# A change to a kernel

A Trainium2 kernel in Tile. Each change is traced through the code before it is run; then its result is given, and at the end why.

## The inputs

From the reference program:

~~~python
D_MODEL = 1024
BATCH = 1
SEQ = 2048
DEPTH = 2
N_A_LAYERS = DEPTH // 2
N_B_LAYERS = DEPTH - N_A_LAYERS
SSM_EXPAND = 2
D_INNER = SSM_EXPAND * D_MODEL
SSM_HEAD_DIM = 64
SSM_HEADS = D_INNER // SSM_HEAD_DIM
SSM_GROUPS = 4
SSM_STATE = 128
CONV_WIDTH = 4
CHUNK = 256
CONV_DIM = D_INNER + 2 * SSM_GROUPS * SSM_STATE
SSM_IN_DIM = D_INNER + CONV_DIM + SSM_HEADS
MLA_HEADS = 16
QK_NOPE = 64
QK_ROPE = 32
V_HEAD = 64
Q_LORA = 384
KV_LORA = 256
ROPE_BASE = 10000.0
Q_BLOCK = 128
MLA_IN_DIM = Q_LORA + MLA_HEADS * V_HEAD
EPS = 1e-6
kernel_name = "yoco_mamba2_mla_hybrid"
~~~

The reference program's inputs, by name, type and shape:

~~~text
x: float32 [1, 2048, 1024]
positions: int32 [1, 2048]
g_pre: float32 [2, 1024]
ssm_w_in: float32 [1, 1024, 5152]
ssm_conv_w: float32 [1, 4, 3072]
ssm_conv_b: float32 [1, 3072]
ssm_dt_bias: float32 [1, 32]
ssm_A_log: float32 [1, 32]
ssm_D: float32 [1, 32]
ssm_g_out: float32 [1, 2048]
ssm_w_out: float32 [1, 2048, 1024]
kv_g_in: float32 [1024]
kv_w_down: float32 [1024, 288]
kv_g_latent: float32 [256]
kv_w_up: float32 [256, 2048]
mla_w_in: float32 [1, 1024, 1408]
mla_g_q: float32 [1, 384]
mla_w_uq: float32 [1, 384, 1536]
mla_w_out: float32 [1, 1024, 1024]
g_final: float32 [1024]
~~~

## The kernel

This version passes the check below. Parts that the changes do not touch are left out, as marked.

~~~python
from contextlib import ExitStack, nullcontext
from itertools import zip_longest
import numpy as np
import concourse.bass as bass
import concourse.tile as tile
from concourse import mybir
from concourse._compat import with_exitstack
F32 = mybir.dt.float32
F32R = mybir.dt.float32r
BF16 = mybir.dt.bfloat16
F16 = mybir.dt.float16
I32 = mybir.dt.int32
AF = mybir.ActivationFunctionType
ALU = mybir.AluOpType
AX = mybir.AxisListType
PSUM = bass.MemoryType.PSUM
DRAM = bass.MemoryType.DRAM
P = 128
T = 2048
D = 1024
DI = 2048
G = 4
H = 32
NH = 16
EPS = 1e-6
TB = 512
NB = T // TB
KD = D // P
NEG = -1.0e30
WRAW = 5
WSP = 5
AHEAD = 10
UPS = (0, 1, 2, 3, 6, 4, 5)
SZ = 4
EV0 = ['big', 'Xp', 'big', 'Sp', 'wsp']
EV1 = ['big', 'yT', 'Xp', 'big', 'Sp']
HELD = 3
READY = 6
ROOM = 1600, 500, 250
TURN = 3
MSCALE = 64.0
LN16 = 2.772588722239781
MAGIC = 12582912.0
XSCALE = 1024.0
CSCALE = 2048.0
TINY = 2.0 ** -100
TWO_PI = 6.283185307179586
PI_LO = 3.1415925
INV = [
    1.0, 0.5623413324356079, 0.3162277638912201, 0.17782793939113617,
    0.10000000149011612, 0.05623413249850273, 0.03162277489900589, 0.017782794311642647,
    0.009999999776482582, 0.005623413249850273, 0.003162277629598975, 0.0017782794311642647,
    0.0010000000474974513, 0.000562341301701963, 0.0003162277571391314, 0.00017782794020604342,
]
PACKED = (("ident", P), ("triu", P), ("mask", P), ("g0", KD), ("go", 16), ("cw", 96), ("cb", 24),
          ("g1", KD), ("gk", KD), ("gkl", 2), ("gqs", 3), ("inv", 1),
          ("dtb", H), ("ea", H), ("Dsk", H))
PACK = sum(n for _, n in PACKED)
C1, C2, C3 = 6.28125, 1.93500518798828125e-3, 3.01991598196e-7
class Net:
    def __init__(self, tc, a):
        self.tc, self.nc, self.a = tc, tc.nc, a
        self.n = 0
        self.late = ["y", "Xd", "st0", "st1", "y", "Xd", "st2", "st3"]
    def name(self, s):
        self.n += 1
        return f"{s}_{self.n}"
    def t(self, pool, tag, shape, dt=F32, bufs=None):
        return pool.tile(shape, dt, name=self.name(tag), tag=tag, bufs=bufs)
    def mm3(self, out, l_hi, l_lo, r_hi, r_lo, start, stop):
        mm = self.nc.tensor.matmul
        mm(out, l_hi, r_hi, start=start, stop=False)
        mm(out, l_hi, r_lo, start=False, stop=False)
        mm(out, l_lo, r_hi, start=False, stop=stop)
    def sweep(self, nk, banks, weights, product, evacuate):
        ni, w = len(banks), {}
        order = [(k, i) for i in range(ni) for k in (0, 1)]
        order += [(k, i) for k in range(2, nk - 2) for i in range(ni)]
        order += [(k, i) for i in range(ni) for k in (nk - 2, nk - 1)]
        for n, (k, i) in enumerate(order):
            if k not in w:
                w[k] = weights(k)
# ... lines 83 to 87 left out
    def split(self, hi, lo, src, scale=None):
        nc = self.nc
        if scale is None:
            nc.scalar.activation(hi, src, AF.Copy)
            nc.vector.tensor_tensor(lo, src, hi.bitcast(F32), ALU.subtract)
        else:
            nc.scalar.activation(hi, src, AF.Copy, scale=scale)
            nc.vector.scalar_tensor_tensor(lo, src, scale, hi.bitcast(F32), ALU.mult, ALU.subtract)
    def pair16(self, hi, lo, src, scale=1.0):
        self.nc.scalar.activation(hi, src, AF.Copy, scale=scale)
        self.nc.vector.scalar_tensor_tensor(lo, src, scale, hi, ALU.mult, ALU.subtract)
    def kept(self, d, k, made, last):
        if k not in made:
            with self.tc.high_priority(AHEAD):
                c = min(2, last - k)
                u = self.t(self.wp, "wsp", [P, c, 2, d.shape[3]], F16, bufs=WSP)
                self.nc.sync.dma_start(u, d[k:k + c].rearrange("k p s c -> p k s c"))
            for j in range(c):
                made[k + j] = u[:, j, 0], u[:, j, 1]
        return made[k]
    def kept_late(self, d):
        with self.tc.high_priority(AHEAD):
            tag = self.late[0]
            self.late = self.late[1:] + self.late[:1]
            u = self.t(self.sp, tag, [P, 2, TB], F16, bufs=1 if tag[:2] == "st" else 2)
            self.nc.sync.dma_start(u, d)
        return u[:, 0], u[:, 1]
    def powers(self, ss, n, up, down):
        v = self.nc.vector
        ps = self.t(self.pp, "tr", [P, TB], bufs=4)
        self.nc.tensor.matmul(ps[:, :n], self.ones, ss, start=True, stop=True)
        x = self.t(self.sm, "pwx", [P, 4])[:, :n]
        v.tensor_scalar(x, ps[:, :n], 1e-30, None, ALU.max)
        e, f = (self.t(self.sm, f"pw{i}", [P, 4], I32)[:, :n] for i in range(2))
        v.tensor_scalar(e, x.bitcast(I32), 23, None, ALU.logical_shift_right)
# ... lines 123 to 128 left out
    def w_in(self, kind, g, k):
        w = self.a["ssm_w_in"][k * P:(k + 1) * P]
        if kind == 0:
            return w[:, DI + DI:DI + DI + 1024].rearrange("p (n q c) -> p n q c", n=2, q=G)[:, :, g, :]
        c0 = (2 - kind) * DI + g * 512
        return w[:, c0:c0 + 512]
    def scan(self, g, kinds, place, hold=False, early=0):
        nc = self.nc
        ss = self.t(self.sm, "ss", [P, 3, 4], bufs=2)
        todo = [(kind, i, 4 if kind == 0 else 2) for kind in kinds for i in range(2 if kind == 0 else 4)]
        def fetch(kind, i, per):
            x, n = place(kind), D // per
            for j in range(per):
                d = x[:, j * n:(j + 1) * n]
                nc.sync.dma_start(d.rearrange("p (n c) -> p n c", n=2) if kind == 0 else d,
                                  self.w_in(kind, g, per * i + j))
                if hold:
                    self.held[kind, g, per * i + j] = d
            return x
        ready = []
        for m, (kind, i, per) in enumerate(todo):
            while len(ready) < min(m + 1 + early, len(todo)):
                ready.append(fetch(*todo[len(ready)]))
            junk = self.t(self.sp, "yt", [P, D], BF16, bufs=2)
            nc.scalar.activation(junk, ready[m], AF.Square, accum_out=ss[:, kind, i:i + 1])
            if i == KD // per - 1:
                if kind == 0:
# ... lines 156 to 165 left out
    def settle(self):
        for d, u in self.owed:
            self.nc.sync.dma_start(d, u)
        self.owed = []
    def wpair(self, b, kind, g, k, w):
        if k in w:
            return w.pop(k)
        nc, n = self.nc, 256 if kind == 0 else 512
        with self.tc.high_priority(AHEAD):
            u = self.t(self.wp, "wsp", [P, 2, 2, n], F16, bufs=WSP)
            d = self.wi_d[kind][g, k // 2]
            if b == 0:
                raws = []
                for j in range(2):
                    raw = self.held.pop((kind, g, k + j), None)
                    if raw is None:
                        raw = self.t(self.wp, "wraw", [P, TB], bufs=WRAW)[:, :n]
                        nc.sync.dma_start(raw.rearrange("p (n c) -> p n c", n=2) if kind == 0 else raw,
                                          self.w_in(kind, g, k + j))
                    raws.append(raw)
                self.settle()
                for j, raw in enumerate(raws):
                    self.pair16(u[:, j, 0], u[:, j, 1], raw, self.up[:, g, kind:kind + 1])
                self.owed.append((d, u))
            else:
                self.settle()
# ... lines 192 to 194 left out
    def rsqrt(self, pool, ms, n):
# ... lines 196 to 202 left out
        for _ in range(3):
# ... lines 204 to 210 left out
        return y
    def rows_rms(self, tiles, junk, width):
        nc = self.nc
        ms = self.t(self.sm, "ms", [P, 4])
        for i, (x, j) in enumerate(zip(tiles, junk)):
            nc.scalar.activation(j, x, AF.Square, scale=float(width) ** -0.5,
                                 accum_out=ms[:, i:i + 1])
        return self.rsqrt(self.sm, ms[:, :len(tiles)], len(tiles))
    def transposed(self, tiles, k, tag="tr"):
        ps = self.t(self.pp, tag, [P, TB], bufs=4)
        for i, x in enumerate(tiles):
            self.nc.tensor.transpose(ps[:, i * P:(i + 1) * P], x[:, k * P:(k + 1) * P], self.ident)
        return ps
    def constants(self, cp):
        nc, a = self.nc, self.a
        self.pack = cp.tile([P, PACK], F32, name="pack")
        self.idb = cp.tile([P, P], BF16, name="idb")
        self.mk = cp.tile([P, P], BF16, name="mk")
        at = 0
        for name, n in PACKED:
            setattr(self, name, self.pack[:, at:at + n])
            at += n
    def layer_constants(self, cp):
# ... lines 234 to 238 left out
        self.ones_r = cp.tile([P, P], F32R, name="ones")
        self.ones = self.ones_r.bitcast(F32)
        nc.vector.memset(self.ones, 1.0)
        self.halo = cp.tile([P, 24, 3], F32, name="halo")
        nc.vector.memset(self.halo, 0.0)
        self.halfpi = cp.tile([P, 1], F32, name="halfpi")
        nc.vector.memset(self.halfpi, TWO_PI / 4)
        self.wdt = cp.tile([P, KD, 2, H], F16, name="wdt")
        self.up, self.down = (cp.tile([P, G, 3], F32, name=n) for n in ("up", "down"))
        self.half = cp.tile([P, G], F32, name="half")
        self.xdown = cp.tile([P, 1], F32, name="xdown")
        self.gou, self.wod = (cp.tile([P, n], F32, name=m) for m, n in (("gou", 16), ("wod", G)))
        self.ku = cp.tile([P, 1], F32, name="ku")
        self.gains = cp.tile([P, 2 * KD + 2 + 3 + 2], F32, name="gains")
        at = 0
# ... lines 254 to 256 left out
        self.mdown = cp.tile([P, 5], F32, name="mdown")
        self.kdown, self.qdown, self.ddown, self.gdown, self.ghalf = (self.mdown[:, i:i + 1] for i in range(5))
        self.dtdown = cp.tile([P, 1], F32, name="dtdown")
        ss = self.t(self.sm, "ss", [P, 3, 4], bufs=2)[:, 0, :2]
        junk = self.t(self.sp, "yt", [P, D], BF16, bufs=2)
# ... lines 262 to 275 left out
    def layers(self):
        with ExitStack() as ctx:
            tc = self.tc
            early = ExitStack()
            self.hh = early.enter_context(tc.tile_pool(name="hh", bufs=8, side="right"))
            self.wp = ctx.enter_context(tc.tile_pool(name="wp", bufs=4))
            self.sp = ctx.enter_context(tc.tile_pool(name="sp", bufs=2))
            cp = ctx.enter_context(tc.tile_pool(name="fc", bufs=1))
            self.fd = ctx.enter_context(tc.tile_pool(name="fd", bufs=2, space=DRAM))
            self.mamba(cp)
            self.mla(early)
# ... lines 287 to 289 left out
        self.xn, self.xT, self.dtv, self.conv, self.sz, self.yT, self.rr, self.hs = {}, {}, {}, {}, {}, {}, {}, {}
# ... lines 291 to 293 left out
        self.held, self.owed = {}, []
        first = [self.t(self.sp, "big", [P, D], bufs=2) for _ in range(2)]
        first += [self.t(self.hh, "hs", [P, D], bufs=4) for _ in range(4)]
        first += [self.t(self.sp, "yT", [P, D], bufs=4) for _ in range(4)]
        def later(kind):
            return self.t(self.hh, "hx", [P, D], bufs=4)
        def together(*parts):
            for group in zip_longest(*parts):
                yield
        def beneath(part, *others):
            for _ in part:
                for other in others:
                    next(other, None)
                yield
        def behind(part, n):
            for _ in range(n):
                yield
            yield from part
# ... lines 312 to 318 left out
        def thinned(part, n):
            for m, _ in enumerate(part):
                yield
                if m % n == n - 1:
                    yield
# ... lines 324 to 364 left out
    def second_weights(self):
# ... lines 366 to 368 left out
        def make(todo):
            raws = []
            for m, (src, gain, d) in enumerate(todo):
# ... lines 372 to 381 left out
                yield
        def rows(w, k, c0, n):
            return w[k * P:(k + 1) * P, c0:c0 + n]
        w_in = a["mla_w_in"]
# ... lines 386 to 435 left out
    def second_powers(self):
        nc, v, a = self.nc, self.nc.vector, self.a
        ss, first = self.t(self.sm, "hs", [P, 53], bufs=1), (0, 4, 13, 21, 45)
        def rows(w, k, c0, n):
            return w[k * P:(k + 1) * P, c0:c0 + n]
        pieces = [(rows(a["kv_w_up"], k, c * TB, TB), self.gkl[:, k:k + 1], ((0, 0, TB),))
# ... lines 442 to 448 left out
        at, raws = list(first), []
# ... lines 450 to 470 left out
        ps = self.t(self.pp, "tr", [P, TB], bufs=4)
# ... lines 472 to 482 left out
        for gain, made, i in ((self.gkl, self.gklu, 0), (self.gqs, self.gqu, 1), (self.gk, self.gku, 2),
                              (self.g1, self.g1u, 3)):
# ... lines 485 to 505 left out
    def prep(self, b, gain=None, tag="tr", each=4):
        xs = self.xn.pop(b)
        self.xT[b] = []
        for k in range(KD):
            ps = self.transposed(xs, k, tag)
            u = self.t(self.xq, "xT", [P, 2, TB], F16, bufs=8)
            self.pair16(u[:, 0, :], u[:, 1, :], ps, XSCALE if gain is None else gain[:, k:k + 1])
            self.xT[b].append(u)
            if k % each == each - 1:
                yield
    def xbc(self, b, g):
        nc, xT = self.nc, self.xT[b]
        outs = []
        for kind, chans, tag, bufs in ((0, [16 + g, 20 + g], "BC", 4), (1, [4 * g + j for j in range(4)], "xs", 8)):
            banks, made = [self.t(self.pp, "mm", [P, TB], bufs=4) for _ in chans], {}
            def weights(k):
                return self.wpair(b, kind, g, k, made)
            def product(bank, k, i, w, start, stop):
                s = slice(i * P, (i + 1) * P)
                self.mm3(bank, w[0][:, s], w[1][:, s], xT[k][:, 0, :], xT[k][:, 1, :], start, stop)
            def evacuate(bank, i):
                ch = chans[i]
                raw = self.t(self.sp, "craw", [P, TB + 3], bufs=3)
# ... lines 529 to 542 left out
    def zgate(self, b, g):
        nc, xT = self.nc, self.xT[b]
        banks, out, made = [self.t(self.pp, "mm", [P, TB], bufs=4) for _ in range(4)], [], {}
        def weights(k):
            return self.wpair(b, 2, g, k, made)
        def product(bank, k, i, w, start, stop):
            s = slice(i * P, (i + 1) * P)
            self.mm3(bank, xT[k][:, 0, s], xT[k][:, 1, s], *w, start, stop)
        def evacuate(bank, i):
            sz = self.t(self.sp, "sz", [P, TB], bufs=SZ)
            nc.scalar.activation(sz, bank, AF.Tanh, scale=self.half[:, g:g + 1])
            nc.vector.scalar_tensor_tensor(sz, sz, 1.0, bank, ALU.add, ALU.mult)
            out.append(sz)
        yield from self.sweep(KD, banks, weights, product, evacuate)
        self.sz[b, g] = out
    def rows_out(self, g, n, j):
        r0 = g * 512 + j * P
        return self.a["ssm_w_out"][r0:r0 + P, n * TB:(n + 1) * TB]
    def out_power(self, g):
# ... lines 562 to 576 left out
        yield
    def w_out(self, b, g, n, j, made):
        if j in made:
            return made.pop(j)
# ... lines 581 to 603 left out
    def outp(self, b, g):
# ... lines 605 to 610 left out
        for n in range(2):
            banks = [self.t(self.pp, "mm", [P, TB], bufs=4) for _ in range(4)]
            made = {}
            def weights(j):
                return self.w_out(b, g, n, j, made)
            def product(bank, j, i, w, start, stop):
                self.mm3(bank, yT[i][:, 0, j, :], yT[i][:, 1, j, :], *w, start, stop)
            def evacuate(bank, i):
                hv = hs[i][:, n * 512:(n + 1) * 512]
                nc.vector.scalar_tensor_tensor(hv, bank, rr[:, i:i + 1], hv, ALU.mult, ALU.add)
# ... lines 621 to 624 left out
    def steps(self, b):
        nc, v, xT = self.nc, self.nc.vector, self.xT[b]
        ps = self.t(self.pp, "tr", [P, TB], bufs=4)
# ... lines 628 to 634 left out
        ps = self.t(self.pp, "tr", [P, TB], bufs=4)
# ... lines 636 to 640 left out
        def tmp(tag):
            return self.t(self.sp, tag, [P, P])
        def b4(x):
            return x.unsqueeze(1).to_broadcast([P, 4, H])
        def v4(x):
            return x.rearrange("p (c h) -> p c h", c=4)
# ... lines 647 to 649 left out
        nc.scalar.activation(e, e, AF.Exp, scale=-1.0)
# ... lines 651 to 662 left out
        ps = self.t(self.pp, "tr", [P, TB], bufs=4)
# ... lines 664 to 668 left out
        nc.scalar.activation(ecum, cum, AF.Exp, scale=-1.0)
        nc.scalar.activation(dec, ps[:, P:2 * P], AF.Exp, scale=-1.0)
        v.tensor_tensor(wend, ps[:, P:2 * P], cum, ALU.subtract)
        nc.scalar.activation(wend, wend, AF.Exp, scale=-1.0)
        v.tensor_tensor(wend, wend, dt, ALU.mult)
        v.tensor_copy(cT, ps[:, 2 * P:3 * P])
        d = self.fd.tile([P, P], F32, name=self.name("cumT"), tag="cumT")
# ... lines 676 to 678 left out
    def ssd(self, b, g):
# ... lines 680 to 685 left out
        def v8(x):
            return x.rearrange("p (h d) -> p h d", h=8)
        def pair(tag, n, bufs):
            return self.t(self.sp, tag, [P, 2, n], F32R, bufs=bufs)
        def halves(u, x):
            act(u[:, 0], x, AF.Copy)
            nc.gpsimd.tensor_tensor(u[:, 1], x, u[:, 0].bitcast(F32), ALU.subtract)
            return u
        def turn(y):
            ps = self.t(self.pp, "tr", [P, TB], bufs=4)
            for j in range(4):
                nc.tensor.transpose(ps[:, j * P:(j + 1) * P], y[:, j * P:(j + 1) * P], self.ident)
            u = self.t(self.sp, "yT", [P, 2, 4, P], F16 if b else F32R, bufs=4)
            (self.pair16 if b else self.split)(u[:, 0], u[:, 1], ps.rearrange("p (j t) -> p j t", j=4))
            self.yT[b, g].append(u)
# ... lines 701 to 703 left out
        for c in range(4):
            s = slice(c * P, (c + 1) * P)
            h0 = c * H + g * 8
            def heads(x):
                return x[:, h0:h0 + 8].unsqueeze(2).to_broadcast([P, 8, 64])
            first = b == 0 and c == 0
            last = b == NB - 1 and c == 3
            def between():
                pi = self.t(self.pp, "tr", [P, TB], bufs=4)
                self.mm3(pi, Ct[:, 0], Ct[:, 1], old[:, 0], old[:, 1], True, True)
                t = self.t(self.sp, "yt", [P, TB], bufs=2)
                v.tensor_tensor(v8(t), v8(pi), heads(ecum), ALU.mult)
                return t
            E = self.t(self.sp, "big", [P, D], bufs=2).rearrange("p (h t) -> p h t", h=8)
# ... lines 718 to 726 left out
            CB = self.t(self.sp, "CB", [P, P], bufs=2)
# ... lines 728 to 802 left out
    def ev(self, dt=F32R):
        self.evs = self.evs[1:] + self.evs[:1]
        tag = self.evs[0]
        if tag == "wsp":
            return self.t(self.wp, tag, [P, 2, TB], dt, bufs=WSP)
        bufs = {"big": 2, "yT": 4}.get(tag, 1)
        return self.t(self.sp, tag, [P, 2, TB], dt, bufs=bufs)
    def mla(self, early):
        def go(part, n=99):
            for _ in range(n):
                if next(part, self) is self:
                    break
        for b in range(NB):
# ... lines 816 to 847 left out
            go(after)
            self.xT.pop(NB + b)
            if b == NB - 2:
                early.close()
                self.open_heads()
    def rope_tables(self, b):
# ... lines 854 to 862 left out
        for c in (C1, C2, C3):
            v.scalar_tensor_tensor(ang, k, -c, ang, ALU.mult, ALU.add)
        v.tensor_scalar(ang, ang, PI_LO, -PI_LO, ALU.min, ALU.max)
        cos = self.t(self.sp, "sz", [P, TB], bufs=4)
        v.scalar_tensor_tensor(cos, ang, -1.0, ang, ALU.mult, ALU.max)
        nc.scalar.activation(cos, cos, AF.Sin, scale=-1.0, bias=self.halfpi)
        nc.scalar.activation(ang, ang, AF.Sin)
        return cos, ang
    def rope(self, p1, p2, cos, sin, d1, d2, n, t0, scale=1.0):
        nc, v = self.nc, self.nc.vector
        for pa, fa, pb, fb, op, d in ((p1, cos, p2, sin, ALU.subtract, d1), (p1, sin, p2, cos, ALU.add, d2)):
            x = self.t(self.sp, "cacc", [P, TB], bufs=2)
            y = self.t(self.sp, "craw", [P, TB], bufs=3)
            v.tensor_tensor(x[:n], pa[:n], fa[:n], ALU.mult)
            v.tensor_tensor(y[:n], pb[:n], fb[:n], ALU.mult)
            v.tensor_tensor(x[:n], x[:n], y[:n], op)
            u = self.ev(F16)
            self.pair16(u[:n, 0, :], u[:n, 1, :], x[:n], scale)
            nc.gpsimd.dma_start(d[:, :, t0:t0 + TB], u[:n])
    def token_gemm(self, xT, w, width, tag):
        banks = [self.t(self.pp, tag, [P, TB], bufs=4) for _ in range(4)]
        for k in range(KD):
            u = w(k)
            for i in range(4):
                s = slice(i * P, (i + 1) * P)
                self.mm3(banks[i][:, :width], xT[k][:, 0, s], xT[k][:, 1, s],
                         u[0][:, :width], u[1][:, :width], k == 0, k == KD - 1)
        return banks
    def latent(self, banks, width, total, down):
        nc = self.nc
        raw = [self.t(self.sp, "xs", [P, TB], bufs=8) for _ in range(4)]
        for i in range(4):
            nc.scalar.activation(raw[i][:, :total], banks[i][:, :total], AF.Copy, scale=down)
        nrm = [x[:, :width] for x in raw]
        r = self.rows_rms(nrm, [self.t(self.sp, "yt", [P, D], BF16, bufs=2)[:, :width] for _ in raw], width)
        for i in range(4):
            nc.vector.tensor_scalar(nrm[i], nrm[i], r[:, i:i + 1], None, ALU.mult)
        return nrm, raw
    def turned(self, nrm, scale, tag):
        out = []
        for k in range(nrm[0].shape[1] // P):
            ps = self.transposed(nrm, k)
            u = self.t(self.sp, tag, [P, 2, TB], F16, bufs=4)
            self.pair16(u[:, 0], u[:, 1], ps, scale)
            out.append((u[:, 0], u[:, 1]))
        return out
    def mla_kv_down(self, b, tables):
        nc, made = self.nc, {}
        banks = self.token_gemm(self.xT[NB + b], lambda k: self.kept(self.wd_d, k, made, KD), 288, "mm")
        nrm, raw = self.latent(banks, 256, 288, self.ddown)
        yield
        self.cT = self.turned(nrm, CSCALE, "BC")
        pk = []
        for j in range(2):
            ps = self.t(self.pp, "tr", [P, TB], bufs=4)
            for i in range(4):
                nc.tensor.transpose(ps[0:16, i * P:(i + 1) * P], raw[i][:, 256 + 16 * j:272 + 16 * j], self.ident)
            pk.append(ps)
        self.rope(pk[0], pk[1], *tables, self.kr_d[0:16], self.kr_d[16:32], 16, b * TB, self.ku[:16])
    def mla_cq(self, b):
        made = {}
        banks = self.token_gemm(self.xT[NB + b], lambda k: self.kept(self.wq_d, k, made, KD), 384, "tr")
        nrm, _ = self.latent(banks, 384, 384, self.gdown)
        yield
        self.qT += self.turned(nrm, XSCALE, "yT")
    def mla_gate(self, b, n):
        nc, v, xT, t0, made = self.nc, self.nc.vector, self.xT[NB + b], b * TB, {}
        banks = [self.t(self.pp, "mm" if n == 0 else "tr", [P, TB], bufs=4) for _ in range(4)]
        def weights(k):
            return self.kept_late(self.wg_d[n][k]) if b + n else self.kept(self.wg_d[n], k, made, KD)
        def product(bank, k, i, w, start, stop):
            s = slice(i * P, (i + 1) * P)
            self.mm3(bank, w[0][:, s], w[1][:, s], xT[k][:, 0, :], xT[k][:, 1, :], start, stop)
        def evacuate(bank, i):
            sz = self.t(self.sp, "xs", [P, TB], bufs=8)
            nc.scalar.activation(sz, bank, AF.Tanh, scale=self.ghalf)
            v.scalar_tensor_tensor(sz, sz, 1.0, bank, ALU.add, ALU.mult)
            r0 = n * 512 + i * P
            (nc.sync if b == NB - 1 else nc.gpsimd).dma_start(self.gate_d[r0:r0 + P, t0:t0 + TB], sz)
        yield from self.sweep(KD, banks, weights, product, evacuate)
    def mla_up(self, b, tables):
        nc, cT, t0 = self.nc, self.cT, b * TB
        def bank(tag):
            return self.t(self.pp, tag, [P, TB], bufs=4)
        def chan(xT, u, i, tag):
            ps, s = bank(tag), slice(i * P, (i + 1) * P)
            for k, x in enumerate(xT):
                self.mm3(ps, u[k][0][:, s], u[k][1][:, s], x[0], x[1], k == 0, k == len(xT) - 1)
            return ps
        def out(ps, d, scale):
            u = self.ev(F16)
            self.pair16(u[:, 0, :], u[:, 1, :], ps, scale)
            nc.gpsimd.dma_start(d[:, :, t0:t0 + TB], u)
        def groups():
            for n in UPS:
                made, nk = {}, 2 if n < 4 else 3
                yield n, [self.kept(self.wu_d[n], k, made, nk) for k in range(nk)]
        todo = groups()
        ahead = next(todo)
        while ahead:
            (n, w), ahead = ahead, next(todo, None)
            qT = self.qT
            for i in range(2 if n == 6 else 4):
# ... lines 966 to 968 left out
                elif n < 4:
                    ps, s = bank("tr"), slice(i * P, (i + 1) * P)
                    for k in range(2):
                        self.mm3(ps, cT[k][0][:, s], cT[k][1][:, s], *w[k], k == 0, k == 1)
                    u = self.ev(F16).rearrange("p a b -> p (a b)")
                    uv = u.rearrange("p (h s d) -> p h s d", h=8, s=2)
                    self.pair16(uv[:, :, 1, :], uv[:, :, 0, :], ps.rearrange("p (h d) -> p h d", h=8), 2.0 ** -15)
                    c0 = (n - 2) * 1024
                    nc.gpsimd.dma_start(self.v_d[t0 + i * P:t0 + (i + 1) * P, c0:c0 + 1024], u)
                elif n < 6:
                    out(chan(qT, w, i, "mm"), self.qn_d[r0:r0 + P], self.qdown)
                else:
                    self.rope(chan(qT, w, i, "mm"), chan(qT, w, i + 2, "mm"), *tables, self.q1_d[i * P:(i + 1) * P],
                              self.q2_d[i * P:(i + 1) * P], P, t0, self.qdown)
                yield
    def open_heads(self):
        nc = self.nc
        self.tail = ExitStack()
        self.hp = self.tail.enter_context(
            self.tc.tile_pool(name="hp", bufs=2, side="right", reuse_waits="tile"))
        kv = [self.t(self.hp, f"K{i}", [P, 4 * T], F16, bufs=1) for i in range(2)]
        self.keys = [u[0:98, 0:2 * T].rearrange("p (s t) -> p s t", s=2) for u in kv]
        self.vals = [u[:, 2 * T:2 * T + T // P * 130].rearrange("p (k d) -> p k d", d=130) for u in kv]
        self.quer = {}
        for i in range(2):
            nc.gpsimd.memset(self.keys[i][96:98, 0, :], MSCALE)
            nc.gpsimd.memset(self.vals[i][:, :, 128:130], 2.0 ** -14)
        self.load_k(0, 0, NB - 1)
    def load_vq(self):
        self.load_k(0, NB - 1, NB)
        self.load_q(0, 0)
        self.load_v(0)
        self.load_q(0, 1)
    def load_k(self, h, lo, hi):
        nc, ts, K = self.nc, slice(lo * TB, hi * TB), self.keys[h % 2]
        nc.sync.dma_start(K[0:64, :, ts], self.kn_d[h * 64:(h + 1) * 64, :, ts])
        nc.sync.dma_start(K[64:96, :, ts], self.kr_d[:, :, ts])
    def load_v(self, h):
        V = self.vals[h % 2]
        self.nc.sync.dma_start(V[:, :, 0:128], self.v_d[:, h * P:(h + 1) * P].rearrange("(k p) d -> p k d", p=P))
    def load_q(self, h, n):
        nc, ts = self.nc, slice(n * TB, (n + 1) * TB)
        Q = self.quer[h, n] = self.t(self.xq, "xT", [98, 2, TB], F16, bufs=8)
        nc.sync.dma_start(Q[0:64], self.qn_d[h * 64:(h + 1) * 64, :, ts])
        nc.sync.dma_start(Q[64:80], self.q1_d[h * 16:(h + 1) * 16, :, ts])
        nc.sync.dma_start(Q[80:96], self.q2_d[h * 16:(h + 1) * 16, :, ts])
    def load_wo(self, k):
        raw = self.t(self.wo, "wr", [P, 2, TB], bufs=4)
        self.nc.sync.dma_start(raw.rearrange("p n c -> p (n c)"), self.a["mla_w_out"][k * P:(k + 1) * P, :])
        self.wraw.append(raw)
    def attention(self):
        with ExitStack() as ctx:
            self.wo = self.tail.enter_context(self.tc.tile_pool(name="wo", bufs=1, side="right", reuse_waits="tile"))
            self.wraw = []
            sp = ctx.enter_context(self.tc.tile_pool(name="asp", bufs=2, reuse_waits="tile"))
            self.ap = ctx.enter_context(self.tc.tile_pool(name="ap", bufs=2, space=PSUM, reuse_waits="tile"))
            with self.tc.manual_schedule(engines={mybir.EngineType.PE}):
                self.heads(sp)
    def heads(self, sp):
        nc, v, act, mm = self.nc, self.nc.vector, self.nc.scalar.activation, self.nc.tensor.matmul
        keys, vals, quer = self.keys, self.vals, self.quer
        turned = [self.t(sp, f"nm{i}", [P, 32], F16, bufs=1) for i in range(3)]
        ln16 = self.t(sp, "ln16", [P, 1], bufs=1)
        nc.gpsimd.memset(ln16, LN16)
        for u in turned:
            nc.gpsimd.memset(u, 0.0)
        fence = self.t(sp, "fence", [P, 2 * TB + P], BF16, bufs=1)
        nc.gpsimd.memset(fence[:, :2 * TB], 0.0)
        nc.gpsimd.tensor_copy(fence[:, 2 * TB:], self.mk)
        def cuts(kv):
            first = kv if kv <= 2 * TB else TB if kv <= 3 * TB else 2 * TB
            return [(0, first)] + ([(first, kv - first)] if kv > first else [])
        jobs = [(h, qb) for h in range(NH) for qb in range(NB)]
        chunks, ends, cols = [], [], [0]
        for n, (h, qb) in enumerate(jobs):
            for j in range(4):
                parts = cuts(qb * TB + (j + 1) * P)
                for i, (c0, w) in enumerate(parts):
                    chunks.append((n, j, i, c0, w, i == len(parts) - 1))
                    cols.append(cols[-1] + w + P)
            ends.append(len(chunks))
        duos = [(n, kb) for n, (h, qb) in enumerate(jobs) for kb in range(0, 4 * qb + 4, 2)]
        due = [cols[ends[duos[min(i + (READY if i > 8 else 3), len(duos) - 1)][0]]] for i in range(len(duos))]
        for i in range(len(duos) - 2, -1, -1):
            n, kb = duos[i + 1]
            left = kb - 4 * jobs[n][1]
            due[i] = max(due[i], due[i + 1] - (ROOM[0] if left < 0 else ROOM[1 + left // 2]))
        peak, outs, pairs = {}, {}, {}
        def bank():
            return self.t(self.ap, "s", [P, 2, TB], bufs=3)
        def maxima(n, j, i, c0, w, last):
            h, qb = jobs[n]
            if (j, i) == (0, 0):
                peak[n] = self.t(sp, "mx", [P, 2, 4], bufs=4)
                if n + 2 < len(jobs):
                    self.load_q(*jobs[n + 2])
            Q, K, qs = quer[h, qb], keys[h % 2], slice(j * P, (j + 1) * P)
            s = bank().rearrange("p a b -> p (a b)")
            for at in range(0, w, TB):
                c = min(TB, w - at)
                mm(s[:, at:at + c], Q[0:96, 0, qs], K[0:96, 0, c0 + at:c0 + at + c], start=True, stop=True)
            at = 2 * TB + P - w if last else 0
            junk = self.t(sp, "junk", [P, 2 * TB], BF16, bufs=1)
            v.tensor_tensor_reduce(junk[:, :w], s[:, :w], fence[:, at:at + w], -1.0 / MSCALE,
                                   peak[n][:, i - 1, j:j + 1] if i else 3.0e38, ALU.add, ALU.min,
                                   accum_out=peak[n][:, i, j:j + 1])
            if last and j == 3:
                e = peak.pop(n)[:, i]
                u = turned[n % 3]
                act(u[:, 0:4], e, AF.Copy)
                nc.gpsimd.tensor_tensor(u[:, 4:8], e, u[:, 0:4], ALU.subtract)
                r = self.t(sp, "rT", [P, 32], F16, bufs=2)
                v.transpose(r, u)
                nc.sync.dma_start(self.m_d[n], r)
                rows = self.m_d[n].rearrange("(g r) q -> r g q", r=32)
                for k in range(2):
                    nc.sync.dma_start(quer[h, qb][96 + k:97 + k, 0, :].rearrange("p (j g q) -> p j g q", j=4, q=32),
                                      rows[4 * k:4 * k + 4].unsqueeze(0))
        def scores(n, kb):
            h, qb = jobs[n]
            Q, K, s = quer[h, qb], keys[h % 2], bank()
            ja, jb = max(kb - 4 * qb, 0), max(kb + 1 - 4 * qb, 0)
            at, end = ja * P, 2 * TB - jb * P
            for b, j in enumerate((ja, jb)):
                ks, c = slice((kb + b) * P, (kb + b + 1) * P), slice(j * P, TB)
                o = s[:, 1, 0:TB - j * P] if b else s[:, 0, c]
                mm(o, K[0:98, 0, ks], Q[0:98, 0, c], start=True, stop=False)
                mm(o, K[0:96, 0, ks], Q[0:96, 1, c], start=False, stop=False)
                mm(o, K[0:96, 1, ks], Q[0:96, 0, c], start=False, stop=kb < 4 * qb)
                if kb >= 4 * qb:
                    mm(o[:, 0:P], self.mk, self.idb, start=False, stop=True)
            s = s.rearrange("p a b -> p (a b)")[:, at:end]
            x = self.t(sp, "x", [P, 2 * TB], bufs=3)
            act(x[:, at:end], s, AF.Exp, bias=ln16)
            u = self.t(sp, "PTs", [P, 2, 2 * TB], F16, bufs=HELD + 2)
            act(u[:, 0, at:end], x[:, at:end], AF.Copy)
            if kb < 4 * qb:
                lows(u, x, at, end, nc.gpsimd)
            else:
                fresh.append((u, x, at, end, v))
            return u
        def lows(u, x, at, end, engine):
            cut = [at, TB, end] if engine is nc.gpsimd else [at, end]
            for a, b in zip(cut, cut[1:]):
                engine.tensor_tensor(u[:, 1, a:b], x[:, a:b], u[:, 0, a:b], ALU.subtract)
        def values(n, kb, u):
            h, qb = jobs[n]
            V = vals[h % 2]
            if kb == 0:
                outs[n] = self.t(self.ap, "o", [P, 4, P], bufs=2)
            for b in range(2):
                k = kb + b
                jj = max(k - 4 * qb, 0)
                for j in range(jj, 4):
                    o = outs[n][:, j]
                    at = TB + (j - jj) * P if b else j * P
                    hi, lo = u[:, 0, at:at + P], u[:, 1, at:at + P]
                    mm(o[:, 0:64], hi, V[:, k, 0:64], start=k == 0 and j == 0, stop=False, skip_group_check=True)
                    mm(o[:, 0:65], hi, V[:, k, 64:129], start=False, stop=False, skip_group_check=True)
                    mm(o[:, 0:65], lo, V[:, k, 64:129], start=False, stop=k == 4 * qb + j, skip_group_check=True)
            if kb == 4 * qb + 2:
                finish(n)
            if kb == 4 * NB - 2 and h + 2 < NH:
                self.load_k(h + 2, 0, NB)
                self.load_v(h + 2)
        def finish(n):
            h, qb = jobs[n]
            O = outs.pop(n)
            ri = self.t(sp, "ri", [P, 4], bufs=2)
            v.reciprocal(ri, O[:, :, 64])
            if (h // 2, qb) not in pairs:
                pairs[h // 2, qb] = self.t(sp, "Op", [P, 4, 2, 64], bufs=6)
            v.tensor_tensor(pairs[h // 2, qb][:, :, h % 2, :], O[:, :, 0:64],
                            ri.unsqueeze(2).to_broadcast([P, 4, 64]), ALU.mult)
            if h % 2:
                later.append((step[0] + TURN, lambda: store(h, qb)))
        def store(h, qb):
            op = pairs.pop((h // 2, qb))
            ps = bank()[:, 0]
            for j in range(4):
                nc.tensor.transpose(ps[:, j * P:(j + 1) * P], op[:, j].rearrange("p h d -> p (h d)"), self.ident)
            o = self.t(sp, "Os", [P, TB], bufs=2)
            act(o, ps, AF.Copy)
            r0 = (h // 2) * P
            done = nc.sync.dma_start(self.o_d[r0:r0 + P, qb * TB:(qb + 1) * TB], o)
            if h == NH - 3:
                with self.tc.issue_after(done.ins):
                    self.load_wo(qb)
        step, later, held, fresh, made = [0], [], [], [], 0
        self.load_k(1, 0, NB)
        self.load_v(1)
        def waiting():
            for at, f in list(later):
                if at <= step[0]:
                    later.remove((at, f))
                    f()
        for i, (n, kb) in enumerate(duos):
            step[0] = i
            while cols[made] < due[i]:
                maxima(*chunks[made])
                made += 1
            waiting()
            if fresh:
                lows(*fresh.pop())
            held.append((n, kb, scores(n, kb)))
            if len(held) > HELD:
                values(*held.pop(0))
        lows(*fresh.pop())
        while held:
            step[0] += 1
            values(*held.pop(0))
            waiting()
        while later:
            step[0] += 1
            waiting()
    def back(self):
        nc, a, v, hp = self.nc, self.a, self.nc.vector, self.hp
        with ExitStack() as ctx:
            sp = ctx.enter_context(self.tc.tile_pool(name="bsp", bufs=2, reuse_waits="tile"))
            self.sp = sp
            us = self.t(self.sm, "us", [P, KD])
            nc.sync.dma_start(us, self.us_d.rearrange("(k p) -> p k", p=P))
            W = []
            def weights(k):
                if 2 <= k < 6:
                    W.append(self.t(self.wo, "W", [P, 2, 2, TB], F32R, bufs=4))
                elif k % 2 == 0:
                    pair = self.t(hp, f"K{k // 6}", [P, 2, 2, 2, TB], F32R, bufs=1)
                    W.extend((pair[:, 0], pair[:, 1]))
                hi, lo = W[k][:, :, 0], W[k][:, :, 1]
                nc.scalar.activation(hi, self.wraw[k], AF.Copy)
                nc.gpsimd.tensor_tensor(lo, self.wraw[k], hi.bitcast(F32), ALU.subtract)
                if k + 4 < KD:
                    self.load_wo(k + 4)
            def gated(b, k):
                early = b == 0 and k < 2
                ts, rows = slice(b * TB, (b + 1) * TB), slice(k * P, (k + 1) * P)
                if early:
                    s = self.t(self.xq, "xT", [P, 2, TB], bufs=8)
                else:
                    s = self.t(sp, "os", [P, 2, TB], bufs=3)
                o, gt = s[:, 0], s[:, 1]
                nc.sync.dma_start(o, self.o_d[rows, ts])
                nc.sync.dma_start(gt, self.gate_d[rows, ts])
# ... lines 1213 to 1216 left out
                return u
            def bank(n):
                return self.t(self.pp, ("mm", "tr")[n], [P, TB], bufs=4)
            def products(ps, u, k, i, n):
                s = slice(i * P, (i + 1) * P)
                self.mm3(ps, u[:, 0, s], u[:, 1, s], W[k][:, n, 0], W[k][:, n, 1], k == 0, k == KD - 1)
            def residual(h, ps, n):
                hv = h[:, n * 512:(n + 1) * 512]
                v.tensor_tensor(hv, hv, ps, ALU.add)
            def final(b, tiles, at):
                r = self.rows_rms(tiles, [self.t(sp, "junk", [P, D], BF16, bufs=2) for _ in tiles], D)
                for i, h in enumerate(tiles):
                    r0 = b * TB + (at + i) * P
                    v.scalar_tensor_tensor(h, h, r[:, i:i + 1], gf, ALU.mult, ALU.mult)
                    nc.sync.dma_start(a["out"][r0:r0 + P, :], h)
            def rows(b):
                hs = [self.t(sp, "h", [P, D], bufs=5) for _ in range(4)]
                for i in range(4):
                    r0 = b * TB + i * P
                    nc.sync.dma_start(hs[i], self.h_d[r0:r0 + P, :])
                return hs
            banks = {(n, i): bank(n) for n in range(2) for i in range(4)}
            for k in range(KD):
                weights(k)
# ... lines 1241 to 1244 left out
                if k == 2:
                    gf = sp.tile([P, D], F32, name="gf")
                    nc.sync.dma_start(gf, a["g_final"].partition_broadcast(P))
            hs = rows(0)
            for b in range(1, NB):
# ... lines 1250 to 1259 left out
                if b < NB - 1:
                    for n in range(2):
                        for i in range(4):
                            banks[n, i] = bank(n)
                        for k in range(KD):
                            for i in range(4):
                                products(banks[n, i], oT[k], k, i, n)
            for i, h in enumerate(hs):
                ms = self.t(sp, "ms", [P, 2], bufs=2)
                for n in range(2):
                    ps, hv = bank(n), h[:, n * 512:(n + 1) * 512]
                    for k in range(KD):
                        products(ps, oT[k], k, i, n)
                    residual(h, ps, n)
                    nc.scalar.activation(self.t(sp, "junk", [P, D], BF16, bufs=2)[:, :512], hv, AF.Square,
                                         scale=float(D) ** -0.5, accum_out=ms[:, n:n + 1])
                    if n == 0:
# ... lines 1277 to 1284 left out
    def run(self):
        tc = self.tc
        with ExitStack() as whole:
            cp = whole.enter_context(tc.tile_pool(name="const", bufs=1))
            dp = whole.enter_context(tc.tile_pool(name="dram", bufs=1, space=DRAM))
            banks = ExitStack()
            self.pp = banks.enter_context(tc.tile_pool(name="pp", bufs=4, space=PSUM, reuse_waits="tile"))
            self.sm = whole.enter_context(tc.tile_pool(name="sm", bufs=4))
            self.constants(cp)
            self.h_d = dp.tile([T, D], F32, name="h_d")
            self.gate_d = dp.tile([D, T], F32, name="gate_d")
            self.o_d = dp.tile([D, T], F32, name="o_d")
            self.m_d = dp.tile([NH * NB, P, 32], F16, name="m_d")
            self.qn_d = dp.tile([1024, 2, T], F16, name="qn_d")
            self.q1_d = dp.tile([256, 2, T], F16, name="q1_d")
            self.q2_d = dp.tile([256, 2, T], F16, name="q2_d")
            self.kn_d = dp.tile([1024, 2, T], F16, name="kn_d")
            self.kr_d = dp.tile([32, 2, T], F16, name="kr_d")
            self.v_d = dp.tile([T, 2048], F16, name="v_d")
            self.wd_d = dp.tile([KD, P, 2, 288], F16, name="wd_d")
            self.wq_d = dp.tile([KD, P, 2, 384], F16, name="wq_d")
            self.wg_d = [dp.tile([KD, P, 2, TB], F16, name=f"wg{n}_d") for n in range(2)]
            self.wu_d = [dp.tile([2 if n < 4 else 3, P, 2, TB], F16, name=f"wu{n}_d") for n in range(7)]
            self.us_d = dp.tile([1024], F32, name="us_d")
            self.wi_d = [dp.tile([G, KD // 2, P, 2, 2, n], F16, name=f"wi{i}_d") for i, n in enumerate((256, 512, 512))]
            self.wo_d = dp.tile([G, 2, 2, P, 2, 2, TB], F16, name="wo_d")
            self.xq = whole.enter_context(tc.tile_pool(name="xq", bufs=8, side="right"))
# ... lines 1312 to 1314 left out
            self.pp = banks.enter_context(tc.tile_pool(name="pe", bufs=4, space=PSUM, reuse_waits="tile"))
# ... lines 1316 to 1318 left out
def layout(x, positions, g_pre, ssm_w_in, ssm_conv_w, ssm_conv_b, ssm_dt_bias, ssm_A_log, ssm_D,
           ssm_g_out, ssm_w_out, kv_g_in, kv_w_down, kv_g_latent, kv_w_up, mla_w_in, mla_g_q,
           mla_w_uq, mla_w_out, g_final):
    def cols(v):
        return np.asarray(v).reshape(-1, P).T
    i = np.arange(P)
    up = np.asarray(kv_w_up).reshape(256, NH, 2, 64)
    uq = np.asarray(mla_w_uq)[0].reshape(384, NH, 96)
    pack = {
# ... lines 1328 to 1330 left out
        "inv": np.tile(np.array(INV, np.float32), P // 16)[:, None],
        "g0": cols(g_pre[0]), "g1": cols(g_pre[1]), "go": cols(ssm_g_out[0]),
        "cw": np.asarray(ssm_conv_w)[0].reshape(4, 24, P).transpose(2, 1, 0).reshape(P, 96),
        "cb": cols(ssm_conv_b[0]), "gk": cols(kv_g_in), "gkl": cols(kv_g_latent), "gqs": cols(mla_g_q[0]),
        "dtb": np.tile(np.asarray(ssm_dt_bias), (P, 1)), "ea": np.tile(np.asarray(ssm_A_log), (P, 1)),
        "Dsk": np.tile(np.asarray(ssm_D), (P, 1)),
# ... lines 1337 to 1349 left out
def kernel(**inputs):
    import concourse.bacc as bacc
    from concourse.bass_utils import run_bass_kernel_spmd
    arrays = layout(**inputs)
    nc = bacc.Bacc("TRN2", target_bir_lowering=False, num_devices=1)
    aps = {}
    for k, v in arrays.items():
        aps[k] = nc.dram_tensor(f"in_{k}_dram", v.shape, mybir.dt.from_np(v.dtype), kind="ExternalInput").ap()
    aps["out"] = nc.dram_tensor("out_0_dram", (T, D), F32, kind="ExternalOutput").ap()
# ... lines 1359 to 1363 left out
~~~

## The check

Each version is built for the chip and then run in the instruction-level simulator with its race detector on. The run must end, and the outputs must be finite and agree with the reference within bounds. A version can fail by a data race, a semaphore race, a deadlock, NaN or inf, wrong values, a read of memory that it has not written, or a refusal by the build. The simulator fills memory that was never written with NaN and refuses most reads of bytes that still belong to an earlier tile. Tile gives a tile its slot at its first write; tiles of one tag take their slots in the order in which the code first writes them, while other ready work may be reordered; a deadlock over slots is found when the kernel is built.

## Change 1, to the kernel above

~~~diff
--- before.py
+++ after.py
@@ -36,7 +36,7 @@
 EV1 = ['big', 'yT', 'Xp', 'big', 'Sp']
 HELD = 3
 READY = 6
-ROOM = 1600, 500, 250
+ROOM = 1300, 1100, 700
 TURN = 3
 MSCALE = 64.0
 LN16 = 2.772588722239781
@@ -1032,12 +1032,11 @@
         nc.gpsimd.memset(ln16, LN16)
         for u in turned:
             nc.gpsimd.memset(u, 0.0)
-        fence = self.t(sp, "fence", [P, 2 * TB + P], BF16, bufs=1)
-        nc.gpsimd.memset(fence[:, :2 * TB], 0.0)
-        nc.gpsimd.tensor_copy(fence[:, 2 * TB:], self.mk)
+        fence = self.t(sp, "fence", [P, TB + P], BF16, bufs=1)
+        nc.gpsimd.memset(fence[:, :TB], 0.0)
+        nc.gpsimd.tensor_copy(fence[:, TB:], self.mk)
         def cuts(kv):
-            first = kv if kv <= 2 * TB else TB if kv <= 3 * TB else 2 * TB
-            return [(0, first)] + ([(first, kv - first)] if kv > first else [])
+            return [(at, min(TB, kv - at)) for at in range(0, kv, TB)]
         jobs = [(h, qb) for h in range(NH) for qb in range(NB)]
         chunks, ends, cols = [], [], [0]
         for n, (h, qb) in enumerate(jobs):
@@ -1045,7 +1044,7 @@
                 parts = cuts(qb * TB + (j + 1) * P)
                 for i, (c0, w) in enumerate(parts):
                     chunks.append((n, j, i, c0, w, i == len(parts) - 1))
-                    cols.append(cols[-1] + w + P)
+                    cols.append(cols[-1] + w + 2 * P)
             ends.append(len(chunks))
         duos = [(n, kb) for n, (h, qb) in enumerate(jobs) for kb in range(0, 4 * qb + 4, 2)]
         due = [cols[ends[duos[min(i + (READY if i > 8 else 3), len(duos) - 1)][0]]] for i in range(len(duos))]
@@ -1055,20 +1054,18 @@
             due[i] = max(due[i], due[i + 1] - (ROOM[0] if left < 0 else ROOM[1 + left // 2]))
         peak, outs, pairs = {}, {}, {}
         def bank():
-            return self.t(self.ap, "s", [P, 2, TB], bufs=3)
+            return self.t(self.ap, "s", [P, TB], bufs=6)
         def maxima(n, j, i, c0, w, last):
             h, qb = jobs[n]
             if (j, i) == (0, 0):
-                peak[n] = self.t(sp, "mx", [P, 2, 4], bufs=4)
+                peak[n] = self.t(sp, "mx", [P, 4, 4], bufs=4)
                 if n + 2 < len(jobs):
                     self.load_q(*jobs[n + 2])
             Q, K, qs = quer[h, qb], keys[h % 2], slice(j * P, (j + 1) * P)
-            s = bank().rearrange("p a b -> p (a b)")
-            for at in range(0, w, TB):
-                c = min(TB, w - at)
-                mm(s[:, at:at + c], Q[0:96, 0, qs], K[0:96, 0, c0 + at:c0 + at + c], start=True, stop=True)
-            at = 2 * TB + P - w if last else 0
-            junk = self.t(sp, "junk", [P, 2 * TB], BF16, bufs=1)
+            s = bank()
+            mm(s[:, :w], Q[0:96, 0, qs], K[0:96, 0, c0:c0 + w], start=True, stop=True)
+            at = TB + P - w if last else 0
+            junk = self.t(sp, "junk", [P, TB], BF16, bufs=1)
             v.tensor_tensor_reduce(junk[:, :w], s[:, :w], fence[:, at:at + w], -1.0 / MSCALE,
                                    peak[n][:, i - 1, j:j + 1] if i else 3.0e38, ALU.add, ALU.min,
                                    accum_out=peak[n][:, i, j:j + 1])
@@ -1086,27 +1083,31 @@
                                       rows[4 * k:4 * k + 4].unsqueeze(0))
         def scores(n, kb):
             h, qb = jobs[n]
-            Q, K, s = quer[h, qb], keys[h % 2], bank()
-            ja, jb = max(kb - 4 * qb, 0), max(kb + 1 - 4 * qb, 0)
-            at, end = ja * P, 2 * TB - jb * P
-            for b, j in enumerate((ja, jb)):
+            Q, K = quer[h, qb], keys[h % 2]
+            x = self.t(sp, "x", [P, 2 * TB], bufs=4)
+            u = self.t(sp, "PTs", [P, 2, 2 * TB], F16, bufs=HELD + 2)
+            held.append((n, kb, u))
+            ends = []
+            for b in range(2):
+                j = max(kb + b - 4 * qb, 0)
                 ks, c = slice((kb + b) * P, (kb + b + 1) * P), slice(j * P, TB)
-                o = s[:, 1, 0:TB - j * P] if b else s[:, 0, c]
-                mm(o, K[0:98, 0, ks], Q[0:98, 0, c], start=True, stop=False)
-                mm(o, K[0:96, 0, ks], Q[0:96, 1, c], start=False, stop=False)
-                mm(o, K[0:96, 1, ks], Q[0:96, 0, c], start=False, stop=kb < 4 * qb)
+                s = bank()[:, c]
+                mm(s, K[0:98, 0, ks], Q[0:98, 0, c], start=True, stop=False)
+                mm(s, K[0:96, 0, ks], Q[0:96, 1, c], start=False, stop=False)
+                mm(s, K[0:96, 1, ks], Q[0:96, 0, c], start=False, stop=kb < 4 * qb)
                 if kb >= 4 * qb:
-                    mm(o[:, 0:P], self.mk, self.idb, start=False, stop=True)
-            s = s.rearrange("p a b -> p (a b)")[:, at:end]
-            x = self.t(sp, "x", [P, 2 * TB], bufs=3)
-            act(x[:, at:end], s, AF.Exp, bias=ln16)
-            u = self.t(sp, "PTs", [P, 2, 2 * TB], F16, bufs=HELD + 2)
+                    mm(s[:, 0:P], self.mk, self.idb, start=False, stop=True)
+                o = x[:, TB:2 * TB - j * P] if b else x[:, c]
+                act(o, s, AF.Exp, bias=ln16)
+                ends.append(j * P)
+                if b == 0:
+                    yield
+            at, end = ends[0], 2 * TB - ends[1]
             act(u[:, 0, at:end], x[:, at:end], AF.Copy)
             if kb < 4 * qb:
                 lows(u, x, at, end, nc.gpsimd)
             else:
                 fresh.append((u, x, at, end, v))
-            return u
         def lows(u, x, at, end, engine):
             cut = [at, TB, end] if engine is nc.gpsimd else [at, end]
             for a, b in zip(cut, cut[1:]):
@@ -1126,6 +1127,8 @@
                     mm(o[:, 0:64], hi, V[:, k, 0:64], start=k == 0 and j == 0, stop=False, skip_group_check=True)
                     mm(o[:, 0:65], hi, V[:, k, 64:129], start=False, stop=False, skip_group_check=True)
                     mm(o[:, 0:65], lo, V[:, k, 64:129], start=False, stop=k == 4 * qb + j, skip_group_check=True)
+                if b == 0:
+                    yield
             if kb == 4 * qb + 2:
                 finish(n)
             if kb == 4 * NB - 2 and h + 2 < NH:
@@ -1144,7 +1147,7 @@
                 later.append((step[0] + TURN, lambda: store(h, qb)))
         def store(h, qb):
             op = pairs.pop((h // 2, qb))
-            ps = bank()[:, 0]
+            ps = bank()
             for j in range(4):
                 nc.tensor.transpose(ps[:, j * P:(j + 1) * P], op[:, j].rearrange("p h d -> p (h d)"), self.ident)
             o = self.t(sp, "Os", [P, TB], bufs=2)
@@ -1162,21 +1165,34 @@
                 if at <= step[0]:
                     later.remove((at, f))
                     f()
+        def some(due):
+            nonlocal made
+            while cols[made] < due:
+                maxima(*chunks[made])
+                made += 1
+        some(due[0])
         for i, (n, kb) in enumerate(duos):
             step[0] = i
-            while cols[made] < due[i]:
-                maxima(*chunks[made])
-                made += 1
+            old, base = fresh[:], cols[made]
+            fresh.clear()
+            first = scores(n, kb)
+            second = values(*held.pop(0)) if len(held) > HELD - 1 and i >= HELD else iter(())
+            next(first, None)
+            some(base + (due[i] - base) // 3)
+            next(first, None)
+            while old:
+                lows(*old.pop(0))
+            next(second, None)
+            some(base + (due[i] - base) * 2 // 3)
             waiting()
-            if fresh:
-                lows(*fresh.pop())
-            held.append((n, kb, scores(n, kb)))
-            if len(held) > HELD:
-                values(*held.pop(0))
-        lows(*fresh.pop())
+            next(second, None)
+            some(due[i])
+        while fresh:
+            lows(*fresh.pop(0))
         while held:
             step[0] += 1
-            values(*held.pop(0))
+            for _ in values(*held.pop(0)):
+                pass
             waiting()
         while later:
             step[0] += 1
~~~

### Trace

1. The diff, hunk by hunk.
 - `ROOM` goes from 1600, 500, 250 to 1300, 1100, 700. It feeds only `due`.
 - `fence` shrinks from 2*TB+P to TB+P columns. `cuts` now yields pieces of at most 512.
 - `cols` adds `w + 2 * P` per chunk instead of `w + P`.
 - `bank` becomes tag "s" of shape [P, TB] with 6 slots. `mx` becomes [P, 4, 4]. `maxima` issues one matmul per chunk. `junk` is [P, TB].
 - `scores` is a generator with two PSUM tiles and two Exp calls. It appends to `held` itself, and "x" has 4 slots.
 - `values` is a generator with one yield.
 - `store` uses a whole "s" tile.
 - The loop uses `some`, calls `some(due[0])` before the first duo, and interleaves thirds of the work.

2. PSUM. A [P, 512] F32 tile is 2048 bytes, one bank. Six "s" tiles plus two "o" tiles of [P, 4, P] (2048 bytes) make 8 banks, exactly the number the Trainium skill's PSUM page gives. The old 3 tiles of 2 banks plus 2 also made 8. Each new matmul writes at most 512 fp32, one bank. That closes.

3. Chunk arithmetic. With kv=640, `cuts` gives (0,512),(512,128). The last piece has w=128 and at=512+128-128=512, so it reads fence[512:640], which is the mask. With w=512, at=128 reads 384 zeros and then the mask. The first index of `mx` reaches 3 for kv=2048, inside [P, 4, 4]. Chunk i seeds from `peak[n][:, i - 1, j:j + 1]`, written one chunk before. These accesses are sound.

4. Generators. At i=0,1,2 nothing is popped and `held` grows to 3. At i=3, `len(held) > HELD - 1` holds, so duo 0 is popped and duo 3 appended. The lag is three duos, as before. PTs has 5 slots against 4 live tiles. The lows of diagonal duo i-1 are written in iteration i, and its values are read in iteration i+2. `scores` receives two nexts and `values` two, so both finish. The local `ends` in `scores` hides only the outer list, which `scores` does not need.

5. Exp output. For b=0, x[:, jP:512] is written. For b=1, x[:, 512:1024-jP] is written. `at, end` covers exactly their union. `lows` reads u[:, 0] over the same range. No unwritten byte is read here.

6. Are the maxima of job n traced before `scores(n, ...)`? Scores of duo i now precede `some(due[i])`, so they depend on due[i-1]. That value reaches the job of duo i+5 (or i+2 early on), and `some(due[0])` covers duo 0. The lower bound on progress is met.

7. Is there an upper bound? How far ahead can `due` push the maxima? Cost per job under the new `cols`:
 - qb=0: 1280 + 4*256 = 2304
 - qb=1: 3328 + 8*256 = 5376
 - qb=2: 5376 + 12*256 = 8448
 - qb=3: 7424 + 16*256 = 11520

 One head is 27648, and all 16 heads are 442368.

 The backward pass, `due[i] = max(due[i], due[i + 1] - ...)`, lets one head's 20 duos absorb only their rooms: 12 duos with left<0, 4 with left 0 and 4 with left 2. That is 12*1300 + 4*1100 + 4*700 = 22800. This is below 27648, so 4848 columns per head are pushed towards the front and pile up.

 Before the change the job costs were 1792 + 3840 + 6400 + 8448 = 20480, against 12*1600 + 4*500 + 4*250 = 22200. There the backlog drained within each head.

8. Running the pass backwards. There are 320 duos, and the last job (63) owns duos 312 to 319. With READY=6, due[306] = 442368. From 306 back to 6 there are 300 duos, fifteen full periods, worth 15*22800 = 342000. Hence due[6] >= 100368. The rooms of duos 1 to 6 are 700, 1300, 1300, 1100, 700, 1300, together 6400. Hence due[0] >= 93968.

 Three heads take 82944, leaving 11024. Jobs 12 and 13 take 7680 of that. So `some(due[0])` issues the maxima of jobs 0 to 13 in full and part of job 14 before any `scores` call.

9. What that burst needs. Each first chunk runs `self.load_q(*jobs[n + 2])`, a new tile of tag "xT" with `bufs=8`. `load_vq` takes jobs 0 and 1, and the maxima of jobs 0 to 5 load jobs 2 to 7, so eight tiles are live. The first chunk of job 6 loads job 8, the ninth. Its first write needs the slot of job 0's Q, or of another of those eight.

 Can any be released? All of jobs 0 to 7 are still to be read by `mm(s, K[0:98, 0, ks], Q[0:98, 0, c], ...)` in `scores`. Their tiles remain in use until those matmuls have run.

10. Can the tensor engine run those scores first? `with self.tc.manual_schedule(engines={mybir.EngineType.PE})` wraps `heads`, so PE keeps the code's order. The Trainium skill's TensorE page also has MATMULs start and complete in program order. The maxima matmuls of job 8 read `Q[0:96, 0, qs]` of the ninth tile and stand before `scores(0, 0)`. The cycle is: job 8's maxima wait for its Q load, the load waits for job 0's slot, the slot waits for `scores` of job 0, and that sits behind job 8's maxima on PE.

11. A second effect of the same burst. Maxima of jobs 8 to 14 use `keys[h % 2]` for heads 2 and 3, yet `self.load_k(h + 2, 0, NB)` is traced only in the last `values` of heads 0 and 1. Those maxima would be formed from the keys of heads 0 and 1. This would give wrong shifts, but it comes after the blocked slot.

12. Remaining places. `store` takes a one-bank tile and transposes four 128-column blocks into it, which fits. In SBUF, "x" grows by 4096 bytes per partition, while `fence` and `junk` each give back 1024. The growth is small, and the total cannot be formed because code is left out. The omitted lines of `run` and `back` do not touch this schedule.

13. Weighing. The cycle over the eight "xT" slots follows from fixed numbers and a fixed PE order, so it holds on every schedule. Slot deadlocks are found while the kernel is built, ahead of any value comparison over the stale keys. The forecast is a deadlock from the maxima running about fourteen jobs ahead.

Verdict before the run: it deadlocks (chance of passing: 3 in 100).

### Result

The version deadlocked.

~~~text
DeadlockException: Deadlock detected!
Tile xT_4131_21958 (needed by I-21959, InstDMACopy from kernel.py::1012) is waiting for a slot of tag 'xT' of pool 'xq' (bufs=8); all of that tag's slots are held by xT_3978_21454, xT_3979_21459, xT_4009_21678, xT_4020_21706, xT_4039_21750, xT_4066_21810, xT_4101_21886, xT_4112_21914.
If the tiles on a line above must be live at the same time, raise bufs= for their tag or give some of them another tag.
  line 1375, in kernel: with tile.TileContext(nc) as tc:
~~~

## Trying a fix

Steps 7 to 10 found this fault. The message's xT_4131_21958, needed by the InstDMACopy I-21959, is job 8's Q; the eight holders are the tiles of jobs 0 to 7. A repair must give `ROOM` at least 27648 per head, to match `w + 2 * P`.

~~~diff
--- before.py
+++ after.py
@@ -37,5 +37,5 @@
 HELD = 3
 READY = 6
-ROOM = 1300, 1100, 700
+ROOM = 1600, 1300, 850
 TURN = 3
 MSCALE = 64.0
~~~

Each head now absorbs 12*1600 + 4*1300 + 4*850 = 27800 columns against 27648, so no backlog crosses heads. `due[0]` falls to 19696, inside job 3, and maxima stay at most four jobs ahead. Head 2's maxima start in iteration 27, after its `load_k` in iteration 22. Only 152 columns are spare, but the count is exact. Remaining risks are the SBUF total, up about 2 KiB per partition, and faults the deadlock hid. Chance of passing: 87 in 100.

The patched version passed the check.

The run confirms that 27800 columns of room per head remove the slot deadlock and that no hidden fault the check can see remains; the patched version was not run on a chip. Two sentences of the try are too strong. Room of 27648 per head is not the least that a repair needs: a small shortfall only adds up over the heads, and the deadlock comes when maxima that need a ninth `xT` tile stand on PE before the scores that free the first. Nor is it true that no backlog crosses heads: the 19696 of `due[0]` is set by duo 26, in head 1, as 55296 less the 35600 of room in duos 1 to 26. What the room stops is growth of the backlog from head to head. The patch cures the fault for the check. It gives up the smaller first `ROOM` value, and raises the other two further. `w + P` in `cols`, at 22528 against 22800, would be another place, which no run tested.

## Why change 1 failed

The rule that decides is that a slot must be released before its next tile is written; it comes from the message, and the counts come from the code. PE keeps the order of the code under `manual_schedule`, so the release cannot move ahead of the maxima. Before the change these lines were protected by 22200 columns of room against a cost of 20480 per head.

On a chip. The build stops while the instructions are being ordered, so no program exists and nothing reaches a chip.

The trace in hindsight. Steps 7 to 10 decided it, and their counts hold. The last sentence of step 7 is false as worded: before the change the backlog did not drain within each head, because duo 26, in head 1, set `due[0]` at 40960 - 28000 = 12960. It did not grow from head to head, which is what the argument needs. The recount gives the same values: 27648, 22800, 100368, 6400, 93968 and 11024. Step 12 rested on left-out lines of `run` and `back`; the pass shows that they did not stand in the way. Step 11's stale keys could not show in the failing version, whose build stopped first. The patched version does not have them: `due[22]`, for the iteration in which head 0's last `values` traces `load_k`, works out at 49946, below the 55296 where head 2's maxima begin.

To carry over. When a change raises the per-chunk cost or lowers the allowance in a backward lead computation, compare the cost of one period with the allowance of one period. If the cost is larger, the lead grows with every period towards index 0. In either case, run the recurrence and count the live tiles at every index against `bufs`: in the patched version the lead is three jobs at index 0 and four at indices 17 to 19.
